# A change to a kernel

A Trainium2 kernel in raw Bass. Each change is traced through the code before it is run; then its result is given, and at the end why.

## The inputs

From the reference program:

~~~python
D_MODEL = 2048
BATCH = 1
SEQ = 512
DEPTH = 1
CHUNK = 64
Q_BLOCK = 128
EPS = 1e-6
ATT_HEADS = 8
ATT_KV_HEADS = 2
HEAD_DIM = 128
ATT_WIDTH = ATT_HEADS * HEAD_DIM
KV_WIDTH = ATT_KV_HEADS * HEAD_DIM
IDX_HEADS = 16
IDX_DIM = 64
INDEX_TOPK = 256
ROPE_THETA = 500000.0
ROPE_FRACTION = 4
SSM_GROUP_CH = 16
SSM_GROUPS = 32
SSM_WIDTH = SSM_GROUPS * SSM_GROUP_CH
SSM_STATE = 64
DT_MIN = 0.001
DT_MAX = 0.1
N_BRANCH = 2
SPLITS = (ATT_WIDTH, KV_WIDTH, KV_WIDTH, ATT_WIDTH,
          IDX_HEADS * IDX_DIM, IDX_DIM, IDX_HEADS,
          SSM_WIDTH, SSM_WIDTH,
          N_BRANCH * D_MODEL)
IN_WIDTH = sum(SPLITS)
kernel_name = "hybrid_dsa_s5_gated_merge"
_drawn_inputs = setup_inputs
def setup_inputs(seed: int = 0) -> dict:
    key = jax.random.key(seed)
    ks = jax.random.split(key, 20)
    f32 = jnp.float32
    def nrm(k, shape, scale):
        return jax.random.normal(k, shape, f32) * scale
    x = jax.random.normal(ks[0], (BATCH, SEQ, D_MODEL), f32)
    offset = jax.random.randint(ks[1], (BATCH, 1), 0, 4096, dtype=jnp.int32)
    positions = offset + jnp.arange(SEQ, dtype=jnp.int32)[None, :]
    g_norm = 1.0 + nrm(ks[2], (DEPTH, D_MODEL), 0.01)
    w_in = nrm(ks[3], (DEPTH, D_MODEL, IN_WIDTH), D_MODEL ** -0.5)
    b_merge = nrm(ks[4], (DEPTH, N_BRANCH * D_MODEL), 0.01)
    a_re = -0.5 + nrm(ks[5], (DEPTH, SSM_GROUPS, SSM_STATE), 0.01)
    a_im = (math.pi * jnp.arange(SSM_STATE, dtype=f32))[None, None, :] + nrm(ks[6], (DEPTH, SSM_GROUPS, SSM_STATE), 0.01)
    log_dt = jax.random.uniform(ks[7], (DEPTH, SSM_GROUPS), f32, math.log(DT_MIN), math.log(DT_MAX))
    ssm_b_re = nrm(ks[8], (DEPTH, SSM_GROUPS, SSM_STATE, SSM_GROUP_CH), (2 * SSM_GROUP_CH) ** -0.5)
    ssm_b_im = nrm(ks[9], (DEPTH, SSM_GROUPS, SSM_STATE, SSM_GROUP_CH), (2 * SSM_GROUP_CH) ** -0.5)
    ssm_c_re = nrm(ks[10], (DEPTH, SSM_GROUPS, SSM_GROUP_CH, SSM_STATE), SSM_STATE ** -0.5)
    ssm_c_im = nrm(ks[11], (DEPTH, SSM_GROUPS, SSM_GROUP_CH, SSM_STATE), SSM_STATE ** -0.5)
    ssm_d = nrm(ks[12], (DEPTH, SSM_GROUPS, SSM_GROUP_CH), 1.0)
    w_glu = nrm(ks[13], (DEPTH, SSM_WIDTH, SSM_WIDTH), SSM_WIDTH ** -0.5)
    b_glu = nrm(ks[14], (DEPTH, SSM_WIDTH), 0.01)
    w_att_out = nrm(ks[15], (DEPTH, ATT_WIDTH, D_MODEL), ATT_WIDTH ** -0.5)
    w_ssm_out = nrm(ks[16], (DEPTH, SSM_WIDTH, D_MODEL), SSM_WIDTH ** -0.5)
    w_out = nrm(ks[17], (DEPTH, D_MODEL, D_MODEL), D_MODEL ** -0.5)
    g_final = 1.0 + nrm(ks[18], (D_MODEL,), 0.01)
    return {"x": x, "positions": positions, "g_norm": g_norm, "w_in": w_in, "b_merge": b_merge,
            "a_re": a_re, "a_im": a_im, "log_dt": log_dt, "ssm_b_re": ssm_b_re, "ssm_b_im": ssm_b_im,
            "ssm_c_re": ssm_c_re, "ssm_c_im": ssm_c_im, "ssm_d": ssm_d, "w_glu": w_glu, "b_glu": b_glu,
            "w_att_out": w_att_out, "w_ssm_out": w_ssm_out, "w_out": w_out, "g_final": g_final}
def setup_inputs(seed=0):
    import zlib
    import numpy as np
    out = dict(_drawn_inputs(seed))
    spreads = {}
    factors = {'g_norm': 8.0,
     'b_merge': 42.529,
     'a_re': 64.0,
     'a_im': 48.168,
     'log_dt': 49.48,
     'ssm_b_re': 64.0,
     'ssm_b_im': 64.0,
     'ssm_c_re': 64.0,
     'ssm_c_im': 64.0,
     'b_glu': 64.0,
     'g_final': 32.297}
    for name, (base, spread) in spreads.items():
        noise = np.random.default_rng([zlib.crc32(name.encode()), seed]).standard_normal(out[name].shape)
        drawn = base * np.exp(spread * noise) if base else spread * noise
        out[name] = __import__('jax').numpy.asarray(drawn.astype(out[name].dtype))
    for name, factor in factors.items():
        out[name] = (out[name] * factor).astype(out[name].dtype)
    return out
~~~

## The kernel

This version passes the check below. Parts that the changes do not touch are left out, as marked.

~~~python
from contextlib import ExitStack
import concourse.bass as bass
import numpy as np
from concourse import mybir
F32 = mybir.dt.float32
F32R = mybir.dt.float32r
I32 = mybir.dt.int32
ALU = mybir.AluOpType
ACT = mybir.ActivationFunctionType
AX_X = mybir.AxisListType.X
P = 128
SEQ = 512
D = 2048
TOK = SEQ // P
KD = D // P
EPS = 1e-6
HEADS, KV_HEADS, HD = 8, 2, 128
ATT_W, KV_W = HEADS * HD, KV_HEADS * HD
IDX_HEADS, IDX_DIM, TOPK, CHUNK = 16, 64, 128, 64
THETA = 500000.0
GROUPS, GCH, STATE = 32, 16, 64
SSM_W = GROUPS * GCH
PAIRS = GROUPS // 2
QUADS = PAIRS // 4
WIDTHS = (ATT_W, KV_W, KV_W, ATT_W, IDX_HEADS * IDX_DIM, IDX_DIM, IDX_HEADS, SSM_W, SSM_W, 2 * D)
COL_Q, COL_K, COL_V, COL_AG, COL_QI, COL_KI, COL_WI, COL_U, COL_SG, COL_MERGE = (
    int(c) for c in np.cumsum((0,) + WIDTHS[:-1]))
W_BLOCKS = ((COL_QI, 8), (COL_K, 2), (COL_V, 2), (COL_Q, 8), (COL_AG, 8), (COL_U, 4), (COL_SG, 4), (COL_MERGE, 32))
W_TILE = {col + P * i: n for n, (col, i) in enumerate((c, i) for c, m in W_BLOCKS for i in range(m))}
HALF = D // 2
UNIT = 2048
SLOTS = 3
# ... lines 33 to 37 left out
INV_2PI = float(1.0 / (2.0 * np.pi))
TILES = PAIRS // 2
# ... lines 40 to 54 stand in the diff
for _name, _n, _k in SEGMENTS:
    UNIT0[_name], TILE0[_name] = _u, _t
    _u, _t = _u + _n, _t + _n * _k
ITEMS_PER_UNIT = 4
LAG = 4
EARLY_ITEMS = 2
WARM = 4
# ... lines 62 to 67 stand in the diff
def quarter_at(n):
    half, run, k = step_at(n)
    return half * 7 * HALF_K + (3 * k, 3 * HALF_K + 2 * k, 5 * HALF_K + 2 * k)[run]
# ... lines 71 to 77 left out
    for _ in range(3):
# ... lines 79 to 83 left out
def constants():
    row = np.arange(P)
    freq = np.zeros((P, 4), np.float32)
    for dim, first, rows in ((IDX_DIM, 0, row[0:16]), (IDX_DIM, IDX_DIM, row[64:80]), (HD, 32, row[32:64])):
# ... lines 88 to 93 left out
    parity = (row[:, None] // GCH) % 2 == (row[None, :] // STATE)
# ... lines 95 to 104 left out
            "w_tiles": np.stack([w_in[:, :, col:col + P] for col in cols]),
            "x_fm": np.ascontiguousarray(given["x"][0].T.reshape(KD, P, SEQ).transpose(1, 0, 2)),
            "params": np.ascontiguousarray(np.concatenate(params, axis=1))}
def hybrid_kernel(nc, x, positions, b_re, b_im, c_re, c_im, w_glu, w_att_out, w_ssm_out, w_out, g_final,
# ... lines 109 to 111 left out
    w_glu_v = w_glu[0].rearrange("(k p) n -> p k n", p=P)
    w_out_v = w_out[0].rearrange("(k p) n -> p k n", p=P)
# ... lines 114 to 119 stand in the diff
        def region(size):
            at = cursor[0]
            cursor[0] += size
            return at
# ... lines 124 to 131 stand in the diff
        w_hi = at("w_hi", region(8 * KB * SLOTS), [SLOTS, UNIT], F32R)
        uT_at = region(8 * KB)
        uT = at("uT", uT_at, [QUADS, SEQ])
        ident = at("ident", region(KB // 2), [P])
        cols = at("cols", region(32), [4])
        g_cols = at("g_cols", region(160), [40])
        small = at("small", region(960), [240])
        row = at("row", region(2 * KB), [SEQ])
        ones = at("ones", region(KB // 2), [P])
        ang = at("ang", region(4 * KB), [2, SEQ])
# ... lines 142 to 148 left out
        def take(name, shape, dt=F32):
            size = int(np.prod(shape)) * 4
            here = o[0]
# ... lines 152 to 168 left out
        ya = at("ya", r1, [KD, SEQ])
        r2 = region(32 * KB)
# ... lines 171 to 185 left out
        parity = at("parity", o[0], [P])
# ... lines 187 to 191 left out
        y_raw = take("y_raw", [2, HALVES])
        u_turn = take("u_turn", [2, HALVES])
        assert o[0] <= r2 + 16 * KB
        gate_s = at("gate_s", r2, [QUADS, SEQ])
# ... lines 196 to 201 stand in the diff
        r3 = region(16 * KB)
        square = at("square", r3 + 8 * KB, [D])
        o[0] = r3
# ... lines 205 to 207 left out
        assert o[0] + 9 * KB <= r3 + 16 * KB
        probs = take("probs", [3, SEQ])
        assert o[0] <= r3 + 16 * KB
        a_lo = at("a_lo", r3, [HEADS, SEQ], F32R)
# ... lines 212 to 217 stand in the diff
        assert o[0] <= r3 + 16 * KB
        r4 = region(4 * KB)
        gate = at("gate", r4, [2, SEQ])
# ... lines 221 to 227 left out
        wide = [ctx.enter_context(nc.psum_tensor(f"banks{2 * i}", [P, 2, 512], F32)) for i in range(4)]
        banks = [wide[i // 2][:, i % 2, :] for i in range(8)]
        stream_bank, pair_bank, turn_bank, sum_bank = banks[0:2], banks[2:4], banks[4:6], banks[6:8]
        def sem(name):
            return ctx.enter_context(nc.semaphore(name))
        raw_loaded = [sem(f"raw_loaded{i}") for i in range(SLOTS)]
        high_done, split_done = sem("high_done"), sem("split_done")
        tile_done, tile_free = sem("tile_done"), sem("tile_free")
# ... lines 236 to 259 left out
        u_moved, y_moved = ([sem(f"{n}{i}") for i in range(2)] for n in ("u_moved", "y_moved"))
        y_copied = sem("y_copied")
        bu_done, bu_used, x_ready, y_done, gelu_done = (
            sem(n) for n in ("bu_done", "bu_used", "x_ready", "y_done", "gelu_done"))
        gate_ready, gate_used = sem("gate_ready"), sem("gate_used")
        s_ready, g_ready, m_high, m_low = sem("s_ready"), sem("g_ready"), sem("m_high"), sem("m_low")
        bank_taken, squares_done, final_done, stored = (sem(n) for n in ("bank_taken", "squares_done", "final_done", "stored"))
        scale_ready, final_rest_done, first_squared, first_scaled = (sem(n) for n in ("scale_ready", "final_rest_done", "first_squared", "first_scaled"))
        gf_loaded = sem("gf_loaded")
        res_loaded = [sem(f"res_loaded{half}") for half in range(2)]
        q_loaded = [sem(f"q_loaded{i}") for i in range(8)]
# ... lines 271 to 276 stand in the diff
            for name, n, k in reversed(SEGMENTS):
                if u >= UNIT0[name]:
                    return TILE0[name] + (u - UNIT0[name] + 1) * k
            return 0
        def q_parts(h):
            i = h // 2
            return q_even[:, i, :] if h % 2 == 0 else q_odd_a[:, i, :] if i < 2 else q_odd_b[:, i - 2, :]
# ... lines 284 to 293 stand in the diff
        SPLIT_ORDER = [(0, k) for k in range(5)] + [which for n in sorted(SPLIT_AT) for which in SPLIT_AT[n]]
        LAST_TOKENS = (2, 3, 0, 1)
        a_banks, b_banks, c_banks, d_banks = banks[0:2], banks[2:4], banks[4:6], banks[6:8]
        raw_ring, lo_ring, hi_ring = (w[:, :, :].rearrange("p s n -> p (s n)") for w in (w_raw, w_lo, w_hi))
# ... lines 298 to 320 left out
        def _(sp):
            def raw(slot, k):
                return w_raw[:, slot, :].rearrange("p (k n) -> p k n", k=k)
            def load(u, k, source):
                if u >= SLOTS:
                    sp.wait_ge(tile_done, tiles_through(u - SLOTS))
                sp.dma_start(raw(u % SLOTS, k), source).then_inc(raw_loaded[u % SLOTS], 16)
            def w_in_cols(col):
                return w_tiles[W_TILE[col]]
# ... lines 330 to 339 left out
            first = raw(1, KD)
# ... lines 341 to 356 left out
            def turn_u(T):
                i, a = T // 2, T % 2
                if T >= 2:
                    sp.wait_ge(y_done, 4 * T - 4)
                else:
                    sp.wait_ge(tile_done, TILE0["merge0"])
                    sp.wait_ge(u_scaled, QUADS)
                for b in range(2):
                    for par_ in range(2):
                        sp.dma_start(u_turn[64 * b + 32 * par_:64 * b + 32 * par_ + 32, T % 2, :],
                                     uT[64 * a + 32 * b:64 * a + 32 * b + 32, i, par_ * HALVES:(par_ + 1) * HALVES]
# ... lines 368 to 373 stand in the diff
                if n >= 6 and n % 2 == 0 and n // 2 <= TILES:
                    turn_u(n // 2 - 1)
            load(UNIT0["glu"], 4, w_glu_v)
            for i, u in enumerate(units("merge1_first")):
# ... lines 378 to 385 stand in the diff
                g = quarter_at(n)
                for g_ in range(g + first, min(g + end, RING)):
                    slot = (RING_START + g_) % RING // 4
                    sp.wait_ge(tile_done, tiles_through(LAST_UNIT - SLOTS + (slot - LAST_UNIT) % SLOTS))
                if g + end > RING:
                    sp.wait_ge(q_done, max(free_at[h - RING] for h in range(max(g + first, RING), g + end)))
                if which or run == 1:
                    source = w_sums[half, k, :, 2 * run:2 * run + 2, :].rearrange("p i n -> p (i n)")
                else:
                    source = w_out_v[:, k + HALF_K * (run == 2), half * HALF:half * HALF + 512 * (end - first)]
# ... lines 396 to 417 left out
        def _(pool):
# ... lines 419 to 430 left out
            pool.dma_start(g_cols[:, 0:36], params[:, 64:100]).then_inc(late_params_loaded, 16)
            pool.dma_start(small[:, D_COL:D_COL + TILES], params[:, 100:108]).then_inc(late_params_loaded, 16)
            behind = [UNIT0["attgate"]]
            def gates_through(last):
                for u in range(behind[0], min(last, UNIT0["attgate"] + 5) + 1):
                    i = u - UNIT0["attgate"]
                    if i < 6:
                        pool.wait_ge(row_ready, 1)
                        pool.wait_ge(tile_free, TILE0["attgate"] + i + 1)
                        pool.tensor_tensor(gate_a[:, i, :], gate_a[:, i, :], row[:, :], ALU.mult).then_inc(a_gate_scaled, 1)
# ... lines 441 to 446 stand in the diff
                    t2, t1, t4, t3 = (w_sums[half, k0:k0 + 4, :, i, :] for i in range(4))
# ... lines 448 to 463 stand in the diff
                n = len(terms)
                for j, (wh, wl, k) in enumerate(terms):
                    nc.tensor.matmul(out_ap, wh, x_hi[k], start=(j == 0), stop=False)
                    nc.tensor.matmul(out_ap, wh, x_lo[k], start=False, stop=False)
                    last = nc.tensor.matmul(out_ap, wl, x_hi[k], start=False, stop=(j == n - 1))
                    if between and j < n - 1:
                        between(j)
                return last
            def wait_split(u):
# ... lines 473 to 475 left out
                    pe.wait_ge(first_split, 1)
                else:
# ... lines 478 to 499 stand in the diff
            width = IDX_DIM + IDX_HEADS
            kidx_out = stream_bank[0][0:width, :]
# ... lines 502 to 507 left out
            pe.wait_ge(high_done, 1)
            for k in range(KD):
                wh = w_hi[:, 0, k * width:(k + 1) * width]
# ... lines 511 to 630 left out
            def bu_of(T):
# ... lines 632 to 637 left out
                for r, b in ((0, 0), (0, 1), (1, 0), (1, 1)):
                    rows = slice(64 * b, 64 * b + 64)
# ... lines 640 to 657 left out
            for n in range(PAIRS + QUADS):
# ... lines 659 to 661 left out
                if n % 2 == 1 and 1 <= n // 2 <= TILES:
                    y_of(n // 2 - 1)
# ... lines 664 to 676 stand in the diff
                nc.tensor.matmul(bank[:, :], m_hi, lo_ring[:, w], start=False, stop=False)
                nc.tensor.matmul(bank[:, :], m_lo, hi_ring[:, w], start=False, stop=(k == HALF_K - 1)).then_inc(q_done, 1)
# ... lines 679 to 682 left out
            def first_run(n, part, tb):
                half, _, k = step_at(n)
                this, that = columns(tb)
                hi, lo = sums12(k)
# ... lines 687 to 693 left out
            def second_run(n, part, tb):
                half, _, k = step_at(n)
                this, that = columns(tb)
                row = HALF_K + k
# ... lines 698 to 705 left out
            def third_run(n, part, tb):
                half, _, k = step_at(n)
                this, that = columns(tb)
                row = HALF_K + k
# ... lines 710 to 746 left out
        def _(act):
            count = [0]
            def link(ins):
                count[0] += 1
                ins.then_inc(a_step, 1)
                act.wait_ge(a_step, count[0])
# ... lines 753 to 762 stand in the diff
                act.wait_ge(tile_done, t + 1)
                nc.scalar.activation(dst, src, func, **kw).then_inc(tile_free, 1)
# ... lines 765 to 774 left out
            for i, source in enumerate((first_raw, raw_loaded[1])):
                here = slice(i * UNIT // 2, (i + 1) * UNIT // 2)
# ... lines 777 to 989 left out
            def merge1_gate(j):
                act.wait_ge(tile_free, merge1_tile(j) + 1)
                nc.scalar.activation(gate[:, j % 2, :], gate[:, j % 2, :], ACT.Sigmoid,
                                     bias=g_cols[:, 16 + MERGE_ORDER[j]:17 + MERGE_ORDER[j]]).then_inc(gate_ready, 1)
            def high_of_first(k):
                act.wait_ge(sums_made, 2 * k + 2)
                nc.scalar.activation(ya_r[:, k, HALVES:SEQ], ya[:, k, 0:HALVES], ACT.Copy)
                nc.scalar.activation(sums12(k)[0], yb[:, k, :], ACT.Copy).then_inc(m_high, 1)
            def high_of_second(k):
                row = HALF_K + k
                nc.scalar.activation(act_hi[:, row, :], ya[:, row, :], ACT.Copy)
                nc.scalar.activation(act_lo[:, k, :], yb[:, row, :], ACT.Copy).then_inc(m_high, 1)
            def high_of_quarters(n):
                for which in range(len(parts_at(n))):
# ... lines 1004 to 1029 stand in the diff
                act.wait_ge(first_scaled, 2 * TOK)
                nc.scalar.activation(res[:, t, 0:HALF], res[:, t, 0:HALF], ACT.Copy, scale=small[:, 188 + t:189 + t]
                                     ).then_inc(final_done, 1)
# ... lines 1033 to 1077 left out
        def _(dve):
            v = nc.vector
            count = [0]
            def link(ins):
                count[0] += 1
                ins.then_inc(v_step, 1)
                dve.wait_ge(v_step, count[0])
# ... lines 1085 to 1093 stand in the diff
            def rounded(out_ap, in_ap, factor):
                link(v.tensor_scalar(out_ap, in_ap, factor, ROUND, ALU.mult, ALU.add))
                link(v.tensor_scalar(out_ap, out_ap, ROUND, None, ALU.subtract))
# ... lines 1097 to 1114 left out
            n_el = KD * (IDX_DIM + IDX_HEADS)
# ... lines 1116 to 1123 left out
            for i in range(2):
                here = slice(i * UNIT // 2, (i + 1) * UNIT // 2)
# ... lines 1126 to 1183 left out
            for i in range(8):
# ... lines 1185 to 1191 left out
                for h in (2 * i, 2 * i + 1):
# ... lines 1193 to 1195 left out
                    last = v.tensor_tensor(q_parts(h)[low], raw[high], q_parts(h)[high].bitcast(F32), ALU.subtract)
# ... lines 1197 to 1336 left out
            last = v.tensor_tensor(c_nat[:, 1, :, :], c_nat[:, 1, :, :], par_b, ALU.mult)
# ... lines 1338 to 1366 left out
            for T in range(TILES):
                last = v.scalar_tensor_tensor(direct[:, T, :], ident[:, :], small[:, D_COL + T:D_COL + T + 1], direct[:, T, :], ALU.mult, ALU.add)
# ... lines 1369 to 1466 left out
            low_through(UNIT0["glu"])
            scale_s_gate(3)
            low_through(UNIT0["glu"] + 1)
# ... lines 1470 to 1475 stand in the diff
            low_through(UNIT0["merge1_first"] + 1)
            for k in range(QUADS):
                split_s(k, g_ready)
            def scale_late_gate(j):
                t = merge1_tile(j)
# ... lines 1481 to 1491 stand in the diff
                v.tensor_tensor(s3, a21, a11, ALU.subtract)
                link(v.tensor_tensor(s1, a21, a22, ALU.subtract))
                v.tensor_tensor(s2, a11, s1, ALU.subtract).then_inc(sums_made, 1)
                dve.wait_ge(sums_made, 2 * k + 1)
                v.tensor_tensor(s4, a12, s2, ALU.subtract).then_inc(sums_made, 1)
            def low_of_first(k):
                hi, lo = sums12(k)
                dve.wait_ge(m_high, SPLIT_ORDER.index((0, k)) + 1)
                v.tensor_tensor(ya_r[:, k, 0:HALVES], ya[:, k, 0:HALVES], ya_r[:, k, HALVES:SEQ].bitcast(F32), ALU.subtract)
                v.tensor_tensor(lo, yb[:, k, :], hi.bitcast(F32), ALU.subtract).then_inc(m_low, 1)
            def low_of_second(k):
                row = HALF_K + k
                dve.wait_ge(sums_made, 2 * k + 2)
                dve.wait_ge(m_high, SPLIT_ORDER.index((1, k)) + 1)
                v.tensor_tensor(ya_r[:, row, :], ya[:, row, :], act_hi[:, row, :].bitcast(F32), ALU.subtract)
                v.tensor_tensor(act_lo[:, row, :], yb[:, row, :], act_lo[:, k, :].bitcast(F32), ALU.subtract).then_inc(m_low, 1)
            def low_of_quarters(n):
                for which in range(len(parts_at(n))):
                    part = ring(n, *parts_at(n)[which])
                    dve.wait_ge(q_high, group_at(n) + which + 1)
                    v.tensor_tensor(lo_ring[:, part], raw_ring[:, part], hi_ring[:, part].bitcast(F32), ALU.subtract).then_inc(q_split, 1)
# ... lines 1513 to 1538 stand in the diff
            def mix(half):
                n = 3 * HALF_K * half + HALF_K - 1
                if half:
                    dve.wait_ge(shared_added, 8)
                for tb in range(2):
                    dve.wait_ge(q_done, done_at(n, 1, tb))
                    dve.wait_ge(p1_saved, 2 * half + tb + 1)
                    v.tensor_tensor(u2[:, tb, :], b_banks[tb][:, :], kept1[:, tb, :], ALU.subtract).then_inc(u2_made, 1)
# ... lines 1547 to 1636 left out
~~~

## The check

Each version is built for the chip and then run in the instruction-level simulator with its race detector on. The run must end, and the outputs must be finite and agree with the reference within bounds. A version can fail by a data race, a semaphore race, a deadlock, NaN or inf, wrong values, a read of memory that it has not written, or a refusal by the build. The simulator fills memory that was never written with NaN and refuses most reads of bytes that still belong to an earlier tile.

## Change 1, to the kernel above

~~~diff
--- before.py
+++ after.py
@@ -40,15 +40,16 @@
 HALVES = SEQ // 2
 BASE = 16
 X_CHUNKS = ((0, 1), (1, 2), (2, 4), (4, 8), (8, 12), (12, 14), (14, 15), (15, 16))
+SPAIRS = 4
 SEGMENTS = [("kidx", 1, 1), ("qidx", 8, 1), ("k", 2, 1), ("v", 2, 1), ("q", 8, 1), ("attgate", 8, 1), ("u", 4, 1),
             ("attout", 8, 2), ("merge0", 16, 1), ("ssmgate", 4, 1), ("glu", 1, 4), ("merge1_first", 2, 1),
-            ("ssmout", 4, 4), ("merge1", 14, 1), ("out", 0, 1)]
+            ("ssmout", 4, 4), ("merge1_s", 7 * SPAIRS // 2, 2), ("merge1", 14 - 2 * SPAIRS, 1), ("out", 0, 1)]
 EARLY = 2
 HALF_K = KD // 2
-MERGE_ORDER = [0, 1, HALF_K, HALF_K + 1] + [k + HALF_K * i for k in range(2, HALF_K) for i in range(2)]
+MERGE_ORDER = [k + HALF_K * i for k in range(HALF_K) for i in range(2)]
 RING = 4 * SLOTS
-RING_START = 6
 SUM_STEPS = 32
+M_STEPS = 8 * SPAIRS // 2
 PER_UNIT = {name: k for name, _, k in SEGMENTS}
 UNIT0, TILE0 = {}, {}
 _u = _t = 0
@@ -62,6 +63,26 @@
 POOL_UNITS = (23, 24)
 ATT_STEPS = {("attgate", 6): range(0, 5), ("attgate", 7): range(5, 10),
              ("u", 0): range(10, 18), ("u", 1): range(18, 27), ("u", 2): range(27, 35)}
+RING_START = (4 * UNIT0["out"] + 2) % RING
+LATE = EARLY + 2 * SPAIRS
+SUMS_AT = {10: (0, 1, 2), 11: (3, 4, 5), 13: (6,), 15: (7,)}
+FIRST_AT = {12: (0, 1), 13: (2,), 14: (3,)}
+S_FIRST, S_END, S_TILE = UNIT0["merge1_s"], UNIT0["merge1"], TILE0["merge1_s"]
+PRODUCTS = [[(i, p) for p in ((1, 2, 4, 6, 5, 7) if i == 0 else (1, 6, 7, 2, 5, 4, 3))] for i in range(SPAIRS)]
+PRODUCTS[1].insert(3, (0, 3))
+PRODUCTS = [p for pair in PRODUCTS for p in pair]
+EVICT_AT = {(i, p): [(i, c) for c in cs] for i in range(SPAIRS) for p, cs in
+            (((6, ("u2",)), (5, ("u4", "c11")), (7, ("u3", "c22", "c21")), (3, ("c12",))) if i == 0 else
+             ((6, ("u2",)), (7, ("u3",)), (2, ("c11",)), (5, ("u4", "c22")), (4, ("c21",)), (3, ("c12",))))}
+EVICTED = [e for p in PRODUCTS for e in EVICT_AT.get(p, ())]
+def plain(u):
+    return u - (S_END - S_FIRST if u >= S_END else 0)
+def loads_of_slot(u):
+    return sum(v % SLOTS == u % SLOTS and not S_FIRST <= v < S_END for v in range(u + 1))
+def evicted(i, name):
+    return S_TILE + EVICTED.index((i, name)) + 1
+def product_done(i, p):
+    return S_TILE + PRODUCTS.index((i, p)) + 1
 def step_at(n):
     half, run, k = n // (3 * HALF_K), n // HALF_K % 3, n % HALF_K
     return half, run, k
@@ -114,6 +135,10 @@
     x_v = x[0].rearrange("(t p) d -> t p d", p=P)
     out_v = out[0].rearrange("(t p) d -> t p d", p=P)
     w_sums = nc.dram_tensor("w_sums", (2, HALF_K, P, 4, 512), F32).ap()
+    m_sums = nc.dram_tensor("m_sums", (SPAIRS, P, 4, HALF_K, P), F32).ap()
+    kept_y = nc.dram_tensor("kept_y", (KD, P, SEQ), F32).ap()
+    kept_a = nc.dram_tensor("kept_a", (2, P, HALF_K, SEQ // 2), F32).ap()
+    m_tile0 = W_TILE[COL_MERGE + D]
     with ExitStack() as ctx:
         base = -(-nc.sbuf_base // 32) * 32
         cursor = [base]
@@ -124,8 +149,9 @@
         def at(name, offset, shape, dt=F32):
             return nc.alloc_sbuf_tensor_at(name, [P] + shape, dt, offset=offset)
         KB = 1024
-        act_hi = at("act_hi", region(32 * KB), [KD, SEQ], F32R)
-        act_lo = at("act_lo", region(32 * KB), [KD, SEQ], F32R)
+        act_at = region(64 * KB)
+        act_hi, act_lo = at("act_hi", act_at, [KD, SEQ], F32R), at("act_lo", act_at + 32 * KB, [KD, SEQ], F32R)
+        act_hi_raw = at("act_hi_raw", act_at, [KD, SEQ])
         w_at = region(8 * KB * SLOTS)
         w_raw = at("w_raw", w_at, [SLOTS, UNIT])
         w_lo = at("w_lo", w_at, [SLOTS, UNIT], F32R)
@@ -196,6 +222,16 @@
         gate_glu = at("gate_glu", r2 + 8 * KB, [QUADS, SEQ])
         yb = at("yb", r2, [KD, SEQ])
         res = at("res", r2, [TOK, D])
+        half_block = [HALF_K, HALVES]
+        s2_raw, s2_lo, s2_hi = at("s2_raw", r2, half_block), at("s2_lo", r2, half_block, F32R), at("s2_hi", r2 + 8 * KB, half_block, F32R)
+        s1_raw, s1_lo, s1_hi = (at("s1_raw", r2 + 16 * KB, half_block), at("s1_lo", r2 + 16 * KB, half_block, F32R),
+                                at("s1_hi", r2 + 24 * KB, half_block, F32R))
+        a11_hi, a12_hi, a21_hi, a22_hi = (act_hi[:, HALF_K * j:HALF_K * (j + 1), HALVES * i:HALVES * (i + 1)] for i in range(2) for j in range(2))
+        a11_lo, a12_lo, a21_lo, a22_lo = (act_lo[:, HALF_K * j:HALF_K * (j + 1), HALVES * i:HALVES * (i + 1)] for i in range(2) for j in range(2))
+        s3_hi, s3_lo = a21_lo, a21_hi
+        s3_raw = act_hi_raw[:, 0:HALF_K, HALVES:SEQ]
+        y_back = uT
+        k1, u2_, u3_, u4_ = (ang[:, i // 2, HALVES * (i % 2):HALVES * (i % 2 + 1)] for i in range(4))
         square_out = at("square_out", r1, [3, SEQ])
         ya_r = at("ya_r", r1, [KD, SEQ], F32R)
         u2, u4 = at("u2", uT_at, [2, SEQ]), at("u4", uT_at + 4 * KB, [2, SEQ])
@@ -212,6 +248,7 @@
         s_hi = at("s_hi", r3, [QUADS, SEQ], F32R)
         s_lo = at("s_lo", r3 + 8 * KB, [QUADS, SEQ], F32R)
         g_last = at("g_last", r3, [D])
+        s4_raw, s4_lo, s4_hi = at("s4_raw", r3, half_block), at("s4_lo", r3, half_block, F32R), at("s4_hi", r3 + 8 * KB, half_block, F32R)
         o[0] = r3
         prod = take("prod", [4, 2 * HALVES])
         x_ri = take("x_ri", [2, 2, HALVES + 1])
@@ -271,6 +308,11 @@
         sums_made, w_summed, q_high, q_split, q_done = (sem(n) for n in ("sums_made", "w_summed", "q_high", "q_split", "q_done"))
         p1_saved, u2_made, u4_made, shared_added, part_ready = (
             sem(n) for n in ("p1_saved", "u2_made", "u4_made", "shared_added", "part_ready"))
+        m_summed, a_kept, a_back, sum_raw, sum_high, sum_split, k1_ready, gate_scaled = (
+            sem(n) for n in ("m_summed", "a_kept", "a_back", "sum_raw", "sum_high", "sum_split", "k1_ready", "gate_scaled"))
+        block_loaded = [sem(f"block_loaded{i}") for i in range(2 * SLOTS)]
+        block_high, block_split = sem("block_high"), sem("block_split")
+        y_kept, y_loaded = ([sem(f"{n}{i}") for i in range(QUADS)] for n in ("y_kept", "y_loaded"))
         kidx_raw, nmax_ready, bc_loaded = (sem(n) for n in ("kidx_raw", "nmax_ready", "bc_loaded"))
         block = ctx.enter_context(nc.Block())
         def tiles_through(u):
@@ -284,10 +326,16 @@
         def q_slot(i):
             return (q_raw if i % 4 < 2 else ang)[:, i % 2, 0:SEQ - P]
         def merge1_tile(j):
-            return TILE0["merge1_first"] + j if j < EARLY else TILE0["merge1"] + j - EARLY
+            return TILE0["merge1_first"] + j if j < EARLY else TILE0["merge1"] + j - LATE
         def units(name):
             n = dict((s, c) for s, c, _ in SEGMENTS)[name]
             return range(UNIT0[name], UNIT0[name] + n)
+        def block_at(b):
+            return (S_FIRST + b // 2) % SLOTS, slice(b % 2 * UNIT // 2, (b % 2 + 1) * UNIT // 2)
+        bank_sets = (banks[2:6], [stream_bank[TILE0["merge1"] % 2], stream_bank[1 - TILE0["merge1"] % 2], banks[6], banks[7]])
+        def bank_of(i, p):
+            n = (1, 2, 6, 7, 5, 4, 3).index(p)
+            return bank_sets[i % 2][n // 2][:, n % 2 * HALVES:(n % 2 + 1) * HALVES]
         LAST_UNIT = UNIT0["out"]
         BLOCKS = 6 * HALF_K
         SPLIT_AT = {2: [(0, 5), (0, 6)], 3: [(0, 7)], 4: [(1, 0), (1, 1)], 5: [(1, 2), (1, 3)], 6: [(1, 4), (1, 5)], 7: [(1, 6), (1, 7)]}
@@ -368,6 +416,9 @@
                                      ).then_inc(u_moved[T % 2], 16)
             for n, u in enumerate([*units("merge0"), *units("ssmgate")]):
                 load(u, KD, w_in_cols(COL_MERGE + P * n if n < KD else COL_SG + P * (n - KD)))
+                if n == 8:
+                    for i, a in enumerate((a21_hi, a21_lo)):
+                        sp.dma_start(kept_a[i], a.bitcast(F32)).then_inc(a_kept, 16)
                 if n == 2:
                     turn_u(0)
                     turn_u(1)
@@ -378,8 +429,22 @@
                 load(u, KD, w_in_cols(COL_MERGE + D + P * MERGE_ORDER[i]))
             for i, u in enumerate(units("ssmout")):
                 load(u, 4, w_ssm_v[:, :, SSM_W * i:SSM_W * (i + 1)])
+            sp.wait_ge(m_summed, 16 * M_STEPS)
+            for b, (i, p) in enumerate(PRODUCTS):
+                slot, here = block_at(b)
+                sp.wait_ge(tile_done, tiles_through(S_FIRST - SLOTS + b // 2) if b < 2 * SLOTS else S_TILE + b - 2 * SLOTS + 1)
+                if p <= 3:
+                    tile, rows = m_tile0 + 1 + i + HALF_K * (p == 3), slice(HALF_K * (p > 1), HALF_K * (p > 1) + HALF_K)
+                    source = w_tiles[tile][:, rows, :]
+                else:
+                    source = m_sums[i, :, {5: 0, 6: 1, 7: 2, 4: 3}[p]]
+                sp.dma_start(w_raw[:, slot, here].rearrange("p (k n) -> p k n", k=HALF_K), source).then_inc(block_loaded[b % (2 * SLOTS)], 16)
             for i, u in enumerate(units("merge1")):
-                load(u, KD, w_in_cols(COL_MERGE + D + P * MERGE_ORDER[EARLY + i]))
+                load(u, KD, w_in_cols(COL_MERGE + D + P * MERGE_ORDER[LATE + i]))
+                if i == 0:
+                    sp.wait_ge(tile_done, product_done(SPAIRS - 1, 7))
+                    for n, a in enumerate((a21_hi, a21_lo)):
+                        sp.dma_start(a.bitcast(F32), kept_a[n]).then_inc(a_back, 16)
             def load_part(n, which):
                 half, run, k = step_at(n)
                 first, end = parts_at(n)[which]
@@ -441,6 +506,22 @@
                     if u + 2 in POOL_UNITS:
                         low_on_pool(u + 2)
                 behind[0] = max(behind[0], last + 1)
+            m_step = [0]
+            def merge_sums():
+                group, n = divmod(m_step[0], 8)
+                i0 = 2 * group
+                first, second = m_tile0 + 1 + i0, m_tile0 + 1 + i0 + HALF_K
+                b11, b12, b21, b22 = (w_tiles[tile:tile + 2, :, HALF_K * i:HALF_K * (i + 1), :] for i in range(2) for tile in (first, second))
+                t1, t2, t3, t4 = (m_sums[i0:i0 + 2, :, i] for i in range(4))
+                target, source = ((t1, b12), (t3, b22), (t2, b22), (t4, b21), (t1, b11), (t3, b12), (t2, t1), (t4, t2))[n]
+                if n < 4:
+                    pool.dma_start(target, source).then_inc(m_summed, 16)
+                else:
+                    pool.wait_ge(m_summed, 16 * m_step[0])
+                    pool.dma_start(target, source, accum_op=ALU.add).then_inc(m_summed, 16)
+                m_step[0] += 1
+            def sums_unit(step):
+                return UNIT0["k"] + step * 7 // 4
             step = 0
             for half in range(2):
                 for k0 in range(0, HALF_K, 4):
@@ -448,16 +529,28 @@
                     b11, b12, b21, b22 = (w_out[0][(k0 + HALF_K * i) * P:(k0 + 4 + HALF_K * i) * P, half * HALF + 512 * j:half * HALF + 512 * j + 512]
                                           .rearrange("(k p) n -> k p n", p=P) for i in range(2) for j in range(2))
                     for target, source in ((t1, b12), (t3, b22), (t2, b22), (t4, b21)):
-                        gates_through(UNIT0["k"] + 2 * step)
-                        pool.wait_ge(tile_done, tiles_through(UNIT0["k"] + 2 * step))
+                        gates_through(sums_unit(step))
+                        pool.wait_ge(tile_done, tiles_through(sums_unit(step)))
+                        for _ in range(M_STEPS // 8 - 1 if SUM_STEPS - 10 <= step else 1 if step >= SUM_STEPS - 18 else 0):
+                            if m_step[0] < M_STEPS:
+                                merge_sums()
                         pool.dma_start(target, source).then_inc(w_summed, 16)
                         step += 1
                     for target, source in ((t1, b11), (t3, b12), (t2, t1), (t4, t2)):
-                        gates_through(UNIT0["k"] + 2 * step)
-                        pool.wait_ge(tile_done, tiles_through(UNIT0["k"] + 2 * step))
+                        gates_through(sums_unit(step))
+                        pool.wait_ge(tile_done, tiles_through(sums_unit(step)))
+                        for _ in range(M_STEPS // 8 - 1 if SUM_STEPS - 10 <= step else 1 if step >= SUM_STEPS - 18 else 0):
+                            if m_step[0] < M_STEPS:
+                                merge_sums()
                         pool.wait_ge(w_summed, 16 * step)
                         pool.dma_start(target, source, accum_op=ALU.add).then_inc(w_summed, 16)
                         step += 1
+            for kept in y_kept:
+                pool.wait_ge(kept, 16 * KD // QUADS)
+            for j in range(KD):
+                if j >= QUADS:
+                    pool.wait_ge(gate_used, KD + j - QUADS + 1)
+                pool.dma_start(y_back[:, j % QUADS, :], kept_y[MERGE_ORDER[j]]).then_inc(y_loaded[j % QUADS], 16)
         @block.tensor
         def _(pe):
             def product(out_ap, terms, x_hi, x_lo, between):
@@ -478,22 +571,22 @@
                     if u in POOL_UNITS:
                         pe.wait_ge(pool_split, POOL_UNITS.index(u) + 1)
                     else:
-                        pe.wait_ge(split_done, u - 1 - sum(p < u for p in POOL_UNITS))
+                        pe.wait_ge(split_done, plain(u) - 1 - sum(p < u for p in POOL_UNITS))
             h_hi = [act_hi[:, k, :] for k in range(KD)]
             h_lo = [act_lo[:, k, :] for k in range(KD)]
             def project(name, x_hi, x_lo, k_n):
                 per = dict((s, c) for s, _, c in SEGMENTS)[name]
                 n_el = per * P
-                def body(u, i, between=None):
+                def body(u, i, between=None, order=range(k_n)):
                     slot = u % SLOTS
                     wait_split(u)
                     for m in range(per):
                         t = (i * per) + (TILE0[name] + m)
                         parity = t % 2
                         if t >= 2:
-                            pe.wait_ge(tile_free, t - 1)
+                            pe.wait_ge(tile_free, t - 1 if t != TILE0["merge1"] else evicted(SPAIRS - 1, "c11"))
                         terms = [(w_hi[:, slot, k * n_el + m * P:k * n_el + (m + 1) * P],
-                                  w_lo[:, slot, k * n_el + m * P:k * n_el + (m + 1) * P], k) for k in range(k_n)]
+                                  w_lo[:, slot, k * n_el + m * P:k * n_el + (m + 1) * P], k) for k in order]
                         out_ap = stream_bank[parity][:, 0:x_hi[0].shape[-1]]
                         product(out_ap, terms, x_hi, x_lo, between).then_inc(tile_done, 1)
                 return body
@@ -664,13 +757,32 @@
                 project(name, h_hi, h_lo, KD)(UNIT0[name] + i, i)
             sh, sl = [s_hi[:, k, :] for k in range(4)], [s_lo[:, k, :] for k in range(4)]
             pe.wait_ge(s_ready, 4)
-            for name, hi, lo, k_n in (("glu", sh, sl, 4), ("merge1_first", h_hi, h_lo, KD), ("ssmout", sh, sl, 4),
-                                      ("merge1", h_hi, h_lo, KD)):
+            for name, hi, lo, k_n in (("glu", sh, sl, 4), ("merge1_first", h_hi, h_lo, KD), ("ssmout", sh, sl, 4)):
                 if name == "ssmout":
                     pe.wait_ge(g_ready, 4)
                 unit = project(name, hi, lo, k_n)
                 for i, u in enumerate(units(name)):
                     unit(u, i)
+            moving = {1: (a11_hi, a11_lo), 2: (a12_hi, a12_lo), 3: (s4_hi, s4_lo), 4: (a22_hi, a22_lo), 5: (s1_hi, s1_lo),
+                      6: (s2_hi, s2_lo), 7: (s3_hi, s3_lo)}
+            for b, (i, p) in enumerate(PRODUCTS):
+                slot, here = block_at(b)
+                pe.wait_ge(block_split, b + 1)
+                if p in (3, 5, 6, 7):
+                    pe.wait_ge(sum_split, {5: 1, 6: 2, 7: 3, 3: 4}[p])
+                if i >= 2 and p == 1:
+                    pe.wait_ge(tile_free, evicted(i - 2, "c12"))
+                if i == 1 and p == 1:
+                    pe.wait_ge(tile_free, S_TILE)
+                wh, wl = (w[:, slot, here].rearrange("p (k n) -> p k n", k=HALF_K) for w in (w_hi, w_lo))
+                x_hi, x_lo = ([x[:, k, :] for k in range(HALF_K)] for x in moving[p])
+                product(bank_of(i, p), [(wh[:, k, :], wl[:, k, :], k) for k in range(HALF_K)], x_hi, x_lo, None).then_inc(tile_done, 1)
+            unit = project("merge1", h_hi, h_lo, KD)
+            for i, u in enumerate(units("merge1")):
+                if i:
+                    unit(u, i)
+                else:
+                    unit(u, i, lambda n: pe.wait_ge(a_back, 32) if n == HALF_K - 1 else None, [*range(HALF_K, KD), *range(HALF_K)])
             def block_product(bank, n, part, m_hi, m_lo):
                 k, w = step_at(n)[2], ring(n, part, part + 1)
                 nc.tensor.matmul(bank[:, :], m_hi, hi_ring[:, w], start=(k == 0), stop=False)
@@ -753,10 +865,10 @@
             highs = [0]
             def high_through(u_last):
                 for u in range(highs[0], min(u_last + 1, LAST_UNIT)):
-                    if u == 1:
+                    if u == 1 or S_FIRST <= u < S_END:
                         continue
                     n_el = KD * (IDX_DIM + IDX_HEADS) if u == 0 else UNIT
-                    act.wait_ge(raw_loaded[u % SLOTS], 16 * (u // SLOTS + 1))
+                    act.wait_ge(raw_loaded[u % SLOTS], 16 * loads_of_slot(u))
                     nc.scalar.activation(w_hi[:, u % SLOTS, 0:n_el], w_raw[:, u % SLOTS, 0:n_el], ACT.Copy).then_inc(high_done, 1)
                 highs[0] = max(highs[0], u_last + 1)
             def copy_tile(t, dst, src, func=ACT.Copy, **kw):
@@ -1004,26 +1116,68 @@
                     part, j = ring(n, *parts_at(n)[which]), group_at(n) + which
                     act.wait_ge(q_loaded[j % 8], 16 * (j // 8 + 1))
                     nc.scalar.activation(hi_ring[:, part], raw_ring[:, part], ACT.Copy).then_inc(q_high, 1)
+            def high_of_sum(n):
+                raw, hi = ((s1_raw, s1_hi), (s2_raw, s2_hi), (s3_raw, s3_hi), (s4_raw, s4_hi))[n]
+                act.wait_ge(sum_raw, n + 1)
+                nc.scalar.activation(hi[:, :, :], raw[:, :, :], ACT.Copy).then_inc(sum_high, 1)
+            block_highs = [0]
+            def block_high_through(last):
+                for b in range(block_highs[0], min(last + 1, len(PRODUCTS))):
+                    slot, here = block_at(b)
+                    act.wait_ge(block_loaded[b % (2 * SLOTS)], 16 * (b // (2 * SLOTS) + 1))
+                    nc.scalar.activation(w_hi[:, slot, here], w_raw[:, slot, here], ACT.Copy).then_inc(block_high, 1)
+                block_highs[0] = max(block_highs[0], last + 1)
+            def gate_of(j):
+                act.wait_ge(gate_scaled, j - EARLY + 1)
+                nc.scalar.activation(gate[:, j % 2, :], gate[:, j % 2, :], ACT.Sigmoid,
+                                     bias=g_cols[:, 16 + MERGE_ORDER[j]:17 + MERGE_ORDER[j]]).then_inc(gate_ready, 1)
             high_through(UNIT0["glu"] + 2)
+            high_of_sum(0)
             for j in range(EARLY):
                 merge1_gate(j)
+                if j == 0:
+                    high_of_sum(1)
                 high_through(UNIT0["merge1_first"] + j + 2)
             for i in range(KD):
                 t = TILE0["ssmout"] + i
                 if i == 0:
                     act.wait_ge(tile_free, t)
-                copy_tile(t, yb[:, i, :].rearrange("p (k s) -> p s k", s=2), stream_bank[t % 2][:, :].rearrange("p (s k) -> p s k", s=2))
+                if i >= QUADS:
+                    act.wait_ge(y_kept[i % QUADS], 16 * (i // QUADS))
+                copy_tile(t, y_back[:, i % QUADS, :].rearrange("p (k s) -> p s k", s=2), stream_bank[t % 2][:, :].rearrange("p (s k) -> p s k", s=2))
+                act.wait_ge(tile_free, t + 1)
+                act.dma_start(kept_y[i], y_back[:, i % QUADS, :]).then_inc(y_kept[i % QUADS], 16)
                 if i % 4 == 2:
                     high_through(UNIT0["ssmout"] + i // 4 + 2)
-            for j in range(EARLY, KD):
+                if i == 8:
+                    high_of_sum(2)
+                if i in (11, 15):
+                    block_high_through(1 if i == 11 else 3)
+            block_high_through(5)
+            high_of_sum(3)
+            for b, (i, p) in enumerate(PRODUCTS):
+                block_high_through(b + 5)
+                if b == len(PRODUCTS) - 4:
+                    high_through(S_END)
+                if p == 1:
+                    act.wait_ge(tile_done, product_done(i, 1))
+                    if i:
+                        act.wait_ge(tile_free, max(evicted(i - 1, "c11"), evicted(i - 1, "u2")))
+                    nc.scalar.activation(k1, bank_of(i, 1), ACT.Copy).then_inc(k1_ready, 1)
+                for i_, name in EVICT_AT.get((i, p), ()):
+                    if name in ("c21", "c12"):
+                        gate_of(EARLY + 2 * i_ + (name == "c12"))
+            high_through(S_END + 1)
+            for j in range(LATE, KD):
                 if j == KD - 1:
                     high_of_quarters(0)
                     high_of_quarters(1)
                 merge1_gate(j)
-                high_through(UNIT0["merge1"] + j - EARLY + 2)
-                if j in (5, 7, 9, 11):
-                    high_of_first((j - 5) // 2)
-            high_of_first(4)
+                high_through(UNIT0["merge1"] + j - LATE + 2)
+                for k in FIRST_AT.get(j, ()):
+                    high_of_first(k)
+            for k in range(4, 5):
+                high_of_first(k)
             def scale_half(i):
                 t = LAST_TOKENS[i]
                 act.wait_ge(scale_ready, i + 1)
@@ -1085,9 +1239,9 @@
             lows = [2]
             def low_through(u_last):
                 for u in range(lows[0], min(u_last + 1, LAST_UNIT)):
-                    if u in POOL_UNITS:
+                    if u in POOL_UNITS or S_FIRST <= u < S_END:
                         continue
-                    dve.wait_ge(high_done, u)
+                    dve.wait_ge(high_done, plain(u))
                     v.tensor_tensor(w_lo[:, u % SLOTS, :], w_raw[:, u % SLOTS, :], w_hi[:, u % SLOTS, :].bitcast(F32), ALU.subtract
                                     ).then_inc(split_done, 1)
                 lows[0] = max(lows[0], u_last + 1)
@@ -1470,6 +1624,22 @@
             for k in range(QUADS):
                 dve.wait_ge(s_gate_ready, k + 1)
                 link(v.tensor_tensor(uT[:, k, :], uT[:, k, :], gate_s[:, k, :], ALU.mult))
+            def raw_sum(raw, terms):
+                for n, (a, b, op) in enumerate(terms):
+                    ins = v.tensor_tensor(raw, a, b, op)
+                    if n == len(terms) - 1:
+                        ins.then_inc(sum_raw, 1)
+                    else:
+                        link(ins)
+            def low_of_sum(n):
+                raw, hi, lo = ((s1_raw, s1_hi, s1_lo), (s2_raw, s2_hi, s2_lo), (s3_raw, s3_hi, s3_lo), (s4_raw, s4_hi, s4_lo))[n]
+                dve.wait_ge(sum_high, n + 1)
+                v.tensor_tensor(lo[:, :, :], raw[:, :, :], hi[:, :, :].bitcast(F32), ALU.subtract).then_inc(sum_split, 1)
+            def f(ap):
+                return ap.bitcast(F32)
+            raw = s1_raw[:, :, :]
+            raw_sum(raw, ((f(a21_hi), f(a22_hi), ALU.subtract), (raw, f(a21_lo), ALU.add), (raw, f(a22_lo), ALU.subtract)))
+            dve.wait_ge(sum_raw, 1)
             for k in range(QUADS):
                 dve.wait_ge(tile_free, TILE0["glu"] + k + 1)
                 link(v.tensor_tensor(uT[:, k, :], uT[:, k, :], gate_glu[:, k, :], ALU.mult))
@@ -1481,11 +1651,23 @@
                 dve.wait_ge(tile_done, t + 1)
                 dve.wait_ge(tile_free, t)
                 v.tensor_tensor(gate[:, j % 2, :], stream_bank[t % 2][:, :], row[:, :], ALU.mult).then_inc(tile_free, 1)
+            raw = s2_raw[:, :, :]
+            raw_sum(raw, ((f(a11_hi), s1_raw[:, :, :], ALU.subtract), (raw, f(a11_lo), ALU.add)))
+            dve.wait_ge(sum_raw, 2)
             dve.wait_ge(gate_used, KD)
             scale_late_gate(0)
             low_through(UNIT0["ssmout"])
+            low_of_sum(0)
             scale_late_gate(1)
             low_through(UNIT0["ssmout"] + 1)
+            low_of_sum(1)
+            low_through(UNIT0["ssmout"] + 2)
+            dve.wait_ge(a_kept, 32)
+            dve.wait_ge(tile_done, TILE0["ssmout"])
+            raw = s3_raw
+            raw_sum(raw, ((f(a21_hi), f(a11_hi), ALU.subtract), (raw, f(a21_lo), ALU.add), (raw, f(a11_lo), ALU.subtract)))
+            low_through(UNIT0["ssmout"] + 3)
+            low_of_sum(2)
             def sums_of(k):
                 a11, a21, a12, a22 = (ya[:, k + HALF_K * j, HALVES * i:HALVES * i + HALVES] for j in range(2) for i in range(2))
                 s1, s2, s3, s4 = (yb[:, k + HALF_K * j, HALVES * i:HALVES * i + HALVES] for j in range(2) for i in range(2))
@@ -1513,26 +1695,76 @@
             for t in range(TOK):
                 v.memset(small[:, 162 + 4 * t:163 + 4 * t], 0.0)
                 v.memset(small[:, 163 + 4 * t:164 + 4 * t], EPS * D).then_inc(first_scaled, 1)
-            for j in range(KD):
+            def merge_in(j):
                 k = MERGE_ORDER[j]
+                dve.wait_ge(gate_ready, KD + j + 1)
+                dve.wait_ge(y_loaded[j % QUADS], 16 * (j // QUADS + 1))
+                g_ = gate[:, j % 2, :]
+                link(v.tensor_tensor(g_, g_, y_back[:, j % QUADS, :], ALU.mult))
+                v.tensor_tensor(ya[:, k, :], ya[:, k, :], g_, ALU.add).then_inc(gate_used, 1)
+                dve.wait_ge(gate_used, KD + j + 1)
+            block_lows = [0]
+            def block_low_through(last):
+                for b in range(block_lows[0], min(last + 1, len(PRODUCTS))):
+                    slot, here = block_at(b)
+                    dve.wait_ge(block_high, b + 1)
+                    v.tensor_tensor(w_lo[:, slot, here], w_raw[:, slot, here], w_hi[:, slot, here].bitcast(F32), ALU.subtract
+                                    ).then_inc(block_split, 1)
+                block_lows[0] = max(block_lows[0], last + 1)
+            def evict(i, name):
+                g1, g2 = gate[:, 0, :], gate[:, 1, :]
+                early, late = slice(0, HALVES), slice(HALVES, SEQ)
+                out_, p, other, op = {"u2": (u2_, 6, k1, ALU.subtract), "u3": (u3_, 7, u2_, ALU.add), "u4": (u4_, 5, u2_, ALU.add),
+                                      "c11": (g1[:, early], 2, k1, ALU.add), "c21": (g1[:, late], 4, u3_, ALU.subtract),
+                                      "c22": (g2[:, late], 5, u3_, ALU.add), "c12": (g2[:, early], 3, u4_, ALU.add)}[name]
+                if name in ("u2", "c11"):
+                    dve.wait_ge(k1_ready, i + 1)
+                dve.wait_ge(tile_done, product_done(i, p))
+                v.tensor_tensor(out_, bank_of(i, p), other, op).then_inc(tile_free, 1)
+                dve.wait_ge(tile_free, evicted(i, name))
+                if name in ("c21", "c12"):
+                    g_ = (g1, g2)[name == "c12"]
+                    v.tensor_tensor(g_, g_, row[:, :], ALU.mult).then_inc(gate_scaled, 1)
+            block_low_through(3)
+            dve.wait_ge(tile_done, S_TILE)
+            dve.wait_ge(tile_free, S_TILE)
+            raw = s4_raw[:, :, :]
+            raw_sum(raw, ((f(a12_hi), f(s2_hi[:, :, :]), ALU.subtract), (raw, f(a12_lo), ALU.add), (raw, f(s2_lo[:, :, :]), ALU.subtract)))
+            block_low_through(5)
+            low_of_sum(3)
+            for b, (i, p) in enumerate(PRODUCTS):
+                if (i, p) == (0, 5):
+                    merge_in(0)
+                if (i, p) == (0, 7):
+                    merge_in(1)
+                for e in EVICT_AT.get((i, p), ()):
+                    evict(*e)
+                block_low_through(b + 4)
+                if (i, p) == (1, 1):
+                    merge_in(2)
+                if (i, p) == (1, 2):
+                    merge_in(3)
+                if i and p == 3:
+                    merge_in(EARLY + 2 * i)
+                if i >= 2 and p == 6:
+                    merge_in(EARLY + 2 * i - 1)
+                if b == len(PRODUCTS) - 3:
+                    low_through(S_END)
+            low_through(S_END + 1)
+            merge_in(LATE - 1)
+            for j in range(LATE, KD):
                 if j == KD - 1:
                     for n in range(2):
                         low_of_quarters(n)
-                if j < EARLY:
-                    dve.wait_ge(tile_free, TILE0["ssmout"] + k + 1)
-                else:
-                    scale_late_gate(j)
-                dve.wait_ge(gate_ready, KD + j + 1)
-                g_ = gate[:, j % 2, :]
-                link(v.tensor_tensor(g_, g_, yb[:, k, :], ALU.mult))
-                v.tensor_tensor(ya[:, k, :], ya[:, k, :], g_, ALU.add).then_inc(gate_used, 1)
-                if j == EARLY or j % 2 == 1 and j > EARLY:
-                    dve.wait_ge(gate_used, KD + j + 1)
-                    sums_of(j // 2 - (j == EARLY))
-                if j in (6, 8, 10, 12):
-                    low_of_first((j - 6) // 2)
-                low_through(UNIT0["merge1"] + 1 if j == EARLY - 1 else UNIT0["merge1"] + j - EARLY + 2 if j >= EARLY else 0)
-            low_of_first(4)
+                scale_late_gate(j)
+                merge_in(j)
+                for k in SUMS_AT.get(j, ()):
+                    sums_of(k)
+                for k in FIRST_AT.get(j, ()):
+                    low_of_first(k)
+                low_through(UNIT0["merge1"] + j - LATE + 2)
+            for k in range(4, 5):
+                low_of_first(k)
             def add_part(t, col, bank, op=ALU.add):
                 part = res[:, t, col:col + 512]
                 return v.tensor_tensor(part, part, bank[:, :], op)
~~~

### Trace

1. Hunks in order.
 - Constants: `SPAIRS = 4`, new segment `merge1_s`, and the `PRODUCTS`, `EVICT_AT` and `evicted` tables.
 - DRAM: `m_sums`, `kept_y`, `kept_a`.
 - SBUF views: `act_hi_raw` over act, `s1`/`s2` in r2, `s4` in r3, `s3` over a21, `y_back` over uT, `k1,u2_,u3_,u4_` over ang.
 - Semaphores and `bank_of`.
 - SP: keeps a21, loads blocks, restores a21.
 - Pool: `merge_sums`, y reloads.
 - PE: 28 half-width products, reordered first merge1 unit.
 - ACT: block and sum highs, y stores, k1, gates.
 - DVE: sums, evictions, `merge_in`, new sums schedule.

2. Layout. glu is unit 61, merge1_first 62-63, ssmout 64-67, merge1_s 68-81, merge1 82-87, out 88. Tiles: merge1_first 73, ssmout 75, merge1_s 91, merge1 119, out 125. `PRODUCTS` has 6+8+7+7 = 28 entries and `EVICTED` has 28, so both counters reach 119. `RING_START` = 354 % 12 = 6, the old value.

3. Is the algebra right with add-only DMAs? t1=b11+b12, t3=b22+b12, t2=b22+t1, t4=b21+t2; s1=a21-a22, s2=a11-s1, s3=a21-a11, s4=a12-s2.
 - u2=s2·t2-a11·b11, and u3=u2+s3·t3=-a21·b11+a22·t2.
 - c21=a22·t4-u3=a21·b11+a22·b21. c22=s1·t1+u3=a21·b12+a22·b22.
 - u4=u2+s1·t1, so c12=u4+s4·b22=a11·b12+a12·b22. c11 is direct.
 The sources (b11 for p1, b21 for p2, b22 for p3) and the `moving` table match.

4. Weight sums. Two groups need 16 calls, and steps 14..31 offer 18. Each accumulate waits `16 * m_step[0]`, the full outstanding total. SP waits 256. At the new pace, step 7 reaches unit 21 and step 8 unit 23; `gates_through` splits unit 23 after gate 21 and unit 24 after gate 22, so no cycle forms.

5. Block slots. b=0 uses slot 68%3=2 and waits `tiles_through(65)` = 83. b=6 waits 92, product 0 done. b=27 waits 113, product 21 done. `block_loaded[b % 6]` is waited at `16 * (b // 6 + 1)`, one load per semaphore in flight. Unit 82 waits tiles_through(79)=115, blocks 22 and 23. `loads_of_slot(82)` = 28-4 = 24. `plain(82)`=68 equals 67 earlier highs plus one. These counts close.

6. Is a21 destroyed too soon? `kept_a` is stored at n=8, and DVE waits `a_kept` 32 and tile_done 75 before `s3_raw`, so both merge1_first tiles have read it. `s3_hi` replaces a21_lo only after the raw sum. The restore waits product (3,7), count 115. PE runs k=8..15 first and waits `a_back` 32 after term 7, before k=0.

7. Other sums. s1 and s2 cover gate_s and gate_glu only after DVE consumed them, ordered by links. s4 covers s_hi and s_lo after `dve.wait_ge(tile_done, S_TILE)`. `sum_split` counts 1, 2, 3, 4 match p5, p6, p7, p3. The later g_last load into r3 has its waits among lines left out; it stays open.

8. y path. ACT waits `y_kept[i%4]` at 16*(i//4) before reusing a slot, and waits its own tile_free before the store. Pool waits 64 on each semaphore, then reloads `kept_y[MERGE_ORDER[j]]`; for j>=4 it waits gate_used 16+j-3, which follows the linked read in `merge_in(j-4)`. Each y_loaded semaphore holds one transfer in flight.

9. Evictions and gates. Order: b3 u2(0); b4 u4,c11; b5 u3,c22,c21; b7 u2(1); b8 u3(1); b9 c12(0); b10 c11(1); b11 u4(1),c22(1); b12 c21(1); b13 c12(1). u4_(0) is read at b9, before b11 rewrites it. k1(1) waits `max(evicted(0,"c11"), evicted(0,"u2"))`. merge_in(0) precedes c11(0), merge_in(1) precedes c22(0), merge_in(2) at b6 precedes c11(1) at b10, and merge_in(3) at b10 precedes c22(1) at b11. In pairs 2 and 3, merge_in(5), (6), (7) and (8) fall at b15, b20, b22 and b27. The gate buffers stay separate.

10. Cycles? DVE at b waits high b+4, which ACT issues at b-1. ACT's b5 `gate_of(2)` waits DVE's b5, whose highs came at ACT b4. `low_through(S_END)` at DVE b25 follows ACT b24, whose load needs product 23. ssmout: unit 66's high comes at i=2, unit 67's at i=6, s3's high at i=8; DVE takes them in that order. No cycle.

11. Bank reuse. Pair 2 waits c12(0), pair 3 waits c12(1). Pair 1 waits tile_free 91, releasing the stream banks. Tile 119 uses stream_bank[1], pair 3's p1/p2 bank, and waits evicted(3,"c11") = 115; tile 120 waits 119. Whole-bank reuse is covered.

12. Within a pair, p1 and p2 share a bank in halves, as do p6/p7 and p5/p4. ACT reads p1 after product_done(i,1) while PE may be writing p2; DVE reads p6(1) while PE runs p7(1). No line separates them. The Trainium skill's PSUM page says such same-bank accesses at disjoint columns collide on the chip. The bytes are disjoint: columns 0:256 against 256:512. A group's start clears bank bits only after the neighbouring group has finished, so values stand. Whether a byte-ordering check reports this is not settled by the printed lines.

13. New sums schedule. At j=10 pairs 0..4 are merged and k=0,1,2 are summed; j=11 completes pair 5 for 3,4,5; j=13 gives 6 and j=15 gives 7. `FIRST_AT` keeps the order 0,1 / 2 / 3, then 4, matching `SPLIT_ORDER`. `yb` overwrites the s1/s2 space only after tile_done 120.

14. Weighing. Counts, algebra, lifetimes and wait order all close. The one exposed place is the half-bank sharing of step 12, a certain overlap at bank grain but none at byte grain. The unseen g_last load is a smaller doubt. The riskiest new memory access is the a21 overwrite and restore, closed by `pe.wait_ge(a_back, 32)` and the `a_kept` wait. The forecast is a pass, with a bank conflict report as the main alternative.

Verdict before the run: it passes the check (chance of passing: 62 in 100).

### Result

The version failed with a data race.

~~~text
PsumBankConflict: PSUM bank conflict (core 0): Activation READ(banks2) and the earlier PE WRITE(banks2) both use PSUM bank 2, partitions 0-31, and nothing orders them: the earlier instruction is PE instruction #3777 and engine Activation is only synchronized with PE instructions through #3753.
Prior Instruction I-4959 :  PE Matmult out=[dt.float32@banks2_set+256:[[1024, 128], [1, 256]]] in=[dt.float32r@act_hi_49_set+7680:[[8192, 128], [1, 256]], dt.float32r@w_lo_53_set+6016:[[6144, 128], [1, 128]]] start_tensor_calc=False stop_tensor_calc=True tile_size=(128, 128) tile_position=(0, 0)  update:S[tile_done]++1
Current Instruction I-7679 : ACT Activation wait:S[tile_done]>=92 out=[dt.float32@ang_62_set:[[1024, 128], [1, 256]]] in=[dt.float32@banks2_set:[[1024, 128], [1, 256]], 0, 1, 0] func=ActivationFunctionType.Copy  update:S[k1_ready]++1
~~~

## Trying a fix

Step 12 found it: Activation reads `k1` from `banks2` at `tile_done` 92 while PE #3777 ends product (0, 2) beside it. Halves 6/7 and, from pair 1 on, 5/4 repeat the slip. Each neighbour write needs ordering against the read, by a PE wait or a later eviction.

~~~diff
--- before.py
+++ after.py
@@ -771,4 +771,6 @@
                 if p in (3, 5, 6, 7):
                     pe.wait_ge(sum_split, {5: 1, 6: 2, 7: 3, 3: 4}[p])
+                if p == 2:
+                    pe.wait_ge(k1_ready, i + 1)
                 if i >= 2 and p == 1:
                     pe.wait_ge(tile_free, evicted(i - 2, "c12"))
@@ -1720,5 +1722,5 @@
                 if name in ("u2", "c11"):
                     dve.wait_ge(k1_ready, i + 1)
-                dve.wait_ge(tile_done, product_done(i, p))
+                dve.wait_ge(tile_done, max(product_done(i, p), product_done(i, {6: 7, 5: 4}.get(p, p))))
                 v.tensor_tensor(out_, bank_of(i, p), other, op).then_inc(tile_free, 1)
                 dve.wait_ge(tile_free, evicted(i, name))
~~~

Product 2 now follows the `k1` copy, and readers of 6 and 5 follow the writes of 7 and 4. Every delayed eviction looks at most two products ahead, where `block_low_through(b + 4)` has already run, so no cycle appears. The `max` keeps pair 0 right, since its 4 precedes its 5. Counters are unchanged. What remains is a fault hidden until now, chiefly the unseen load of `g_last` over `s4` in r3. Chance of passing: 70 in 100.

The patched version passed the check.

The run confirms the ordering added for the half-bank pairs; the wait on `k1_ready` and the `max` were not tested apart, and the patched version was not run on a chip. One reason given with the patch is inexact: `evict` runs before `block_low_through(b + 4)` in the same turn, so that call has not yet run. The call of the turn before, or `block_low_through(5)` ahead of the loop, already covers the two products ahead, so there is still no cycle. The patch cures the fault and keeps the half-bank layout. It gives up the overlap of the `k1` copy with product 2, and of the evictions of 6 and 5 with products 7 and, from pair 1 on, 4.

## Why change 1 failed

The deciding rule comes from the message and the Trainium skill's PSUM page: engines are kept apart by bank and quadrant, not by address. That page measured PE writes against ScalarE reads, disjoint columns included, raising `PSUM_COLLISION`, mostly with wrong read data. A chip would be harmed whenever the two overlap in time. Before the change each streamed merge tile had a `stream_bank` to itself, and the wait for `tile_free` at `t - 1` put its reader before the next write there.

The trace in hindsight. Step 12 found the exact place: "ACT reads p1 after product_done(i,1) while PE may be writing p2". It also recalled the page's statement about disjoint columns, then set it aside because "The bytes are disjoint", leaving open whether the checker works at byte grain. The page's rule says to guard by bank and quadrant, not by address, which gave the grain before the run. `nc.scalar.activation(k1, bank_of(i, 1), ACT.Copy)` beside a PE loop with no wait on `k1_ready` was enough to forecast a bank conflict.

Step 11's "Whole-bank reuse is covered" is true between pairs but not within one. Step 14's "none at byte grain" weighed the wrong unit, and its statement that "wait order" closes was false, since no wait ordered the reads against the neighbour writes. Step 7 is wrong that `s1` covers `gate_s` or `gate_glu`: `s1` starts at `r2 + 16 * KB`, past both, and only the `s2` views cover them. By the same rule the second case in step 12, DVE reading p6(1) while PE writes p7(1), was a conflict too, though the message names only the first. The patched version delays that read until product 7 is done. The recounted tile, load and wait totals hold.

To carry over. When a change packs two matmul outputs into column halves of one PSUM bank, check that any two accesses by different engines to the same bank and quadrant are ordered, here every ScalarE or VectorE read of one half against the PE write of the other. Disjoint columns do not separate them, because the rule is per bank and quadrant.
